# Deeper expert-weight ring (9 to 11 slots) with slots split over freed SBUF areas, three result buffers instead of four, and the loads re-ordered to match

A Trainium2 kernel in raw Bass, reviewed for correctness before it was run.

## The reference

~~~python
import jax
import jax.numpy as jnp
from jax import lax
import numpy as np
D_MODEL = 1024
BATCH = 1
SEQ = 1024
DEPTH = 1
N_MIXERS = 4
GROUP_W = D_MODEL // N_MIXERS
D_MIX = N_MIXERS * GROUP_W
NORM_EPS = 1e-6
POOL_WINDOWS = (2, 4, 8, 16)
POOL_CG = GROUP_W // 4
HEAD_DIM = 64
ATT_HEADS = GROUP_W // HEAD_DIM
ATT_KV_HEADS = 2
ATT_WINDOW = 128
ATT_BLOCK = 128
CONV_W = 3
RWKV_HEAD = 64
RWKV_HEADS = GROUP_W // RWKV_HEAD
LORA_W = 32
LORA_A = 32
LORA_V = 32
LORA_G = 64
RWKV_GN_EPS = 64e-5
N_A = GROUP_W
N_B = (ATT_HEADS + 2 * ATT_KV_HEADS) * HEAD_DIM
N_C = 3 * GROUP_W
N_D = 3 * GROUP_W + LORA_W + LORA_A + LORA_G
N_IN = N_A + N_B + N_C + N_D
N_GROUPS = 4
EXP_PER_GROUP = 8
N_EXPERTS = N_GROUPS * EXP_PER_GROUP
TOP_K_IN_GROUP = 2
D_EXPERT = 128
kernel_name = 'hybrid_parallel_heads_hmoe'
def rms_norm(x, g):
    xf = x.astype(jnp.float32)
    y = xf * lax.rsqrt(jnp.mean(xf * xf, axis=-1, keepdims=True) + NORM_EPS)
    return (y * g.astype(jnp.float32)).astype(x.dtype)
def pool_mixer(u, w_pool, scale):
    B, T, _ = u.shape
    uf = u.astype(jnp.float32).reshape(B, T, len(POOL_WINDOWS), POOL_CG)
    cs = jnp.cumsum(uf, axis=1)
    count = jnp.arange(1, T + 1, dtype=jnp.float32)[None, :, None]
    diffs = []
    for j, w in enumerate(POOL_WINDOWS):
        cj = cs[:, :, j]
        prev = jnp.pad(cj, ((0, 0), (w, 0), (0, 0)))[:, :T]
        diffs.append((cj - prev) / jnp.minimum(count, w) - uf[:, :, j])
    d = jnp.stack(diffs, axis=2)
    y = jnp.einsum('btgc,gce->btge', d, w_pool.astype(jnp.float32)).reshape(B, T, GROUP_W)
    return (y * scale.astype(jnp.float32)).astype(u.dtype)
def swa_sink_attention(q, k, v, sinks):
    B, T, H, hd = q.shape
    KVH = k.shape[2]
    G = H // KVH
    nb = T // ATT_BLOCK
    f32 = jnp.float32
    qb = q.astype(f32).reshape(B, nb, ATT_BLOCK, KVH, G, hd) * (hd ** -0.5)
    def band(z):
        zp = jnp.pad(z.astype(f32), ((0, 0), (ATT_BLOCK, 0), (0, 0), (0, 0)))
        zp = zp.reshape(B, nb + 1, ATT_BLOCK, KVH, hd)
        return jnp.concatenate([zp[:, :-1], zp[:, 1:]], axis=2)
    kb, vb = band(k), band(v)
    s = jnp.einsum('bnqhgd,bnkhd->bnhgqk', qb, kb)
    qi = jnp.arange(ATT_BLOCK)[:, None]
    ki = jnp.arange(2 * ATT_BLOCK)[None, :]
    dist = qi + ATT_BLOCK - ki
    kpos = (jnp.arange(nb)[:, None, None] - 1) * ATT_BLOCK + ki
    valid = (dist >= 0) & (dist < ATT_WINDOW) & (kpos >= 0)
    slopes = (2.0 ** (-8.0 * jnp.arange(1, H + 1, dtype=f32) / H)).reshape(KVH, G)
    s = s - slopes[:, :, None, None] * dist.astype(f32)
    s = jnp.where(valid[None, :, None, None], s, -jnp.inf)
    sink = sinks.astype(f32).reshape(KVH, G)[None, None, :, :, None, None]
    m = jnp.maximum(jnp.max(s, axis=-1, keepdims=True), sink)
    p = jnp.exp(s - m)
    p = p / (jnp.sum(p, axis=-1, keepdims=True) + jnp.exp(sink - m))
    o = jnp.einsum('bnhgqk,bnkhd->bnqhgd', p, vb)
    return o.reshape(B, T, H * hd).astype(q.dtype)
def short_gated_conv(bg, cg, xin, conv_w):
    z = cg * xin
    y = lax.conv_general_dilated(z, conv_w[:, None, :], window_strides=(1,),
                                 padding=[(CONV_W - 1, 0)],
                                 dimension_numbers=('NWC', 'WIO', 'NWC'),
                                 feature_group_count=GROUP_W)
    return bg * y
def rwkv7_time_mix(p, v_first, mu, w0, w2, a0, a2, g2, k_k, k_a, r_k, ln_g, ln_b, v_res):
    f32 = jnp.float32
    B, T, _ = p.shape
    H, N = RWKV_HEADS, RWKV_HEAD
    p = p.astype(f32)
    prev = jnp.pad(p, ((0, 0), (1, 0), (0, 0)))[:, :-1]
    z = p + (prev - p) * mu.astype(f32)
    cuts = [GROUP_W, 2 * GROUP_W, 3 * GROUP_W, 3 * GROUP_W + LORA_W, 3 * GROUP_W + LORA_W + LORA_A]
    r, k, v, wd, ad, gd = jnp.split(z, cuts, axis=-1)
    w = -jax.nn.softplus(-(w0.astype(f32) + jnp.tanh(wd) @ w2.astype(f32))) - 0.5
    decay = jnp.exp(-jnp.exp(w))
    a = jax.nn.sigmoid(a0.astype(f32) + ad @ a2.astype(f32))
    g = jax.nn.sigmoid(gd) @ g2.astype(f32)
    if v_res is None:
        v_first = v
    else:
        v0, v1, v2 = v_res
        v = v + (v_first - v) * jax.nn.sigmoid(v0.astype(f32) + (v @ v1.astype(f32)) @ v2.astype(f32))
    def heads(t):
        return t.reshape(B, T, H, N)
    kk = heads(k * k_k.astype(f32))
    kk = kk / jnp.maximum(jnp.sqrt(jnp.sum(kk * kk, axis=-1, keepdims=True)), 1e-12)
    k = k * (1.0 + (a - 1.0) * k_a.astype(f32))
    def step(S, inp):
        r_t, w_t, k_t, v_t, kk_t, a_t = inp
        sa = jnp.einsum('bhij,bhj->bhi', S, -kk_t)
        S = (S * w_t[:, :, None, :] + sa[..., :, None] * (kk_t * a_t)[:, :, None, :]
             + v_t[..., :, None] * k_t[..., None, :])
        return S, jnp.einsum('bhij,bhj->bhi', S, r_t)
    def tm(t):
        return jnp.moveaxis(heads(t), 1, 0)
    S0 = jnp.zeros((B, H, N, N), f32)
    _, y = lax.scan(step, S0, (tm(r), tm(decay), tm(k), tm(v), jnp.moveaxis(kk, 1, 0), tm(a)))
    y = jnp.moveaxis(y, 0, 1)
    mean = jnp.mean(y, axis=-1, keepdims=True)
    var = jnp.mean(jnp.square(y - mean), axis=-1, keepdims=True)
    y = ((y - mean) * lax.rsqrt(var + RWKV_GN_EPS)).reshape(B, T, GROUP_W)
    y = y * ln_g.astype(f32) + ln_b.astype(f32)
    bonus = (jnp.sum(heads(r * k * r_k.astype(f32)), axis=-1, keepdims=True) * heads(v)).reshape(B, T, GROUP_W)
    return (y + bonus) * g, v_first
def hier_moe(h, w_grp, b_grp, w_exp, b_exp, w_gate, w_up, w_down):
    B, T, D = h.shape
    f32 = jnp.float32
    hf = h.reshape(B * T, D)
    grp_prob = jax.nn.softmax((hf @ w_grp).astype(f32) + b_grp.astype(f32), axis=-1)
    gp, gi = lax.top_k(grp_prob, 1)
    exp_logits = ((hf @ w_exp).astype(f32) + b_exp.astype(f32)).reshape(-1, N_GROUPS, EXP_PER_GROUP)
    in_grp = jnp.take_along_axis(exp_logits, gi[:, :, None], axis=1)[:, 0]
    ev, ei = lax.top_k(in_grp, TOP_K_IN_GROUP)
    wts = jax.nn.softmax(ev, axis=-1) * gp
    eidx = gi * EXP_PER_GROUP + ei
    gates = jnp.einsum('nk,nke->ne', wts, jax.nn.one_hot(eidx, N_EXPERTS, dtype=f32))
    hg = jnp.einsum('nd,edf->nef', hf, w_gate)
    hu = jnp.einsum('nd,edf->nef', hf, w_up)
    act = jax.nn.silu(hg) * hu * gates[:, :, None].astype(h.dtype)
    y = jnp.einsum('nef,efd->nd', act, w_down)
    return y.reshape(B, T, D)
def setup_inputs(seed: int = 0) -> dict:
    key = jax.random.key(seed)
    keys = jax.random.split(key, 48)
    counter = [0]
    f32 = jnp.float32
    L, D = DEPTH, D_MODEL
    def nxt():
        kk = keys[counter[0]]
        counter[0] += 1
        return kk
    def nrm(shape, scale):
        return jax.random.normal(nxt(), shape, f32) * scale
    def unif(shape, lo, hi):
        return jax.random.uniform(nxt(), shape, f32, lo, hi)
    return {
        'x': nrm((BATCH, SEQ, D), 1.0),
        'c': nrm((BATCH, D), 1.0),
        'w_ada': nrm((L, D, 6 * D), 0.5 * D ** -0.5),
        'b_ada': nrm((L, 6 * D), 0.02),
        'norm1_g': 1.0 + nrm((L, D), 0.05),
        'norm2_g': 1.0 + nrm((L, D), 0.05),
        'w_in': nrm((L, D, N_IN), D ** -0.5),
        'w_out': nrm((L, D_MIX, D), D_MIX ** -0.5),
        'pool_w': nrm((L, len(POOL_WINDOWS), POOL_CG, POOL_CG), POOL_CG ** -0.5),
        'pool_scale': unif((L, GROUP_W), 0.5, 1.5),
        'attn_sinks': nrm((L, ATT_HEADS), 0.5),
        'conv_w': nrm((L, CONV_W, GROUP_W), CONV_W ** -0.5),
        'rwkv_mu': unif((L, N_D), 0.0, 1.0),
        'rwkv_w0': unif((L, GROUP_W), -6.0, -0.5),
        'rwkv_w2': nrm((L, LORA_W, GROUP_W), 0.5 * LORA_W ** -0.5),
        'rwkv_a0': nrm((L, GROUP_W), 0.1),
        'rwkv_a2': nrm((L, LORA_A, GROUP_W), 0.5 * LORA_A ** -0.5),
        'rwkv_g2': nrm((L, LORA_G, GROUP_W), LORA_G ** -0.5),
        'rwkv_k_k': 0.85 + nrm((L, GROUP_W), 0.05),
        'rwkv_k_a': 1.0 + nrm((L, GROUP_W), 0.05),
        'rwkv_r_k': nrm((L, GROUP_W), 0.1),
        'rwkv_ln_g': 1.0 + nrm((L, GROUP_W), 0.05),
        'rwkv_ln_b': nrm((L, GROUP_W), 0.02),
        'rwkv_v0': nrm((L - 1, GROUP_W), 0.1),
        'rwkv_v1': nrm((L - 1, GROUP_W, LORA_V), GROUP_W ** -0.5),
        'rwkv_v2': nrm((L - 1, LORA_V, GROUP_W), 0.5 * LORA_V ** -0.5),
        'moe_w_grp': nrm((L, D, N_GROUPS), D ** -0.5),
        'moe_b_grp': nrm((L, N_GROUPS), 0.01),
        'moe_w_exp': nrm((L, D, N_EXPERTS), D ** -0.5),
        'moe_b_exp': nrm((L, N_EXPERTS), 0.01),
        'moe_w_gate': nrm((L, N_EXPERTS, D, D_EXPERT), D ** -0.5),
        'moe_w_up': nrm((L, N_EXPERTS, D, D_EXPERT), D ** -0.5),
        'moe_w_down': nrm((L, N_EXPERTS, D_EXPERT, D), D_EXPERT ** -0.5),
        'final_g': 1.0 + nrm((D,), 0.05),
    }
def reference(x, c, w_ada, b_ada, norm1_g, norm2_g, w_in, w_out, pool_w, pool_scale, attn_sinks,
              conv_w, rwkv_mu, rwkv_w0, rwkv_w2, rwkv_a0, rwkv_a2, rwkv_g2, rwkv_k_k, rwkv_k_a,
              rwkv_r_k, rwkv_ln_g, rwkv_ln_b, rwkv_v0, rwkv_v1, rwkv_v2, moe_w_grp, moe_b_grp,
              moe_w_exp, moe_b_exp, moe_w_gate, moe_w_up, moe_w_down, final_g):
    B, T, _ = x.shape
    cond = jax.nn.silu(c)
    v_first = None
    for l in range(DEPTH):
        mod = cond @ w_ada[l] + b_ada[l]
        sh1, sc1, gt1, sh2, sc2, gt2 = [m[:, None, :] for m in jnp.split(mod, 6, axis=-1)]
        h = rms_norm(x, norm1_g[l]) * (1.0 + sc1) + sh1
        p = h @ w_in[l]
        pa, pb, pc, pd = jnp.split(p, [N_A, N_A + N_B, N_A + N_B + N_C], axis=-1)
        ya = pool_mixer(pa, pool_w[l], pool_scale[l])
        q, k, v = jnp.split(pb, [ATT_HEADS * HEAD_DIM, (ATT_HEADS + ATT_KV_HEADS) * HEAD_DIM], axis=-1)
        yb = swa_sink_attention(q.reshape(B, T, ATT_HEADS, HEAD_DIM),
                                k.reshape(B, T, ATT_KV_HEADS, HEAD_DIM),
                                v.reshape(B, T, ATT_KV_HEADS, HEAD_DIM), attn_sinks[l])
        bg, cg, xin = jnp.split(pc, 3, axis=-1)
        yc = short_gated_conv(bg, cg, xin, conv_w[l])
        v_res = None if l == 0 else (rwkv_v0[l - 1], rwkv_v1[l - 1], rwkv_v2[l - 1])
        yd, v_first = rwkv7_time_mix(pd, v_first, rwkv_mu[l], rwkv_w0[l], rwkv_w2[l], rwkv_a0[l],
                                     rwkv_a2[l], rwkv_g2[l], rwkv_k_k[l], rwkv_k_a[l], rwkv_r_k[l],
                                     rwkv_ln_g[l], rwkv_ln_b[l], v_res)
        y = jnp.concatenate([ya, yb, yc, yd.astype(x.dtype)], axis=-1) @ w_out[l]
        x = x + gt1 * y
        h2 = rms_norm(x, norm2_g[l]) * (1.0 + sc2) + sh2
        x = x + gt2 * hier_moe(h2, moe_w_grp[l], moe_b_grp[l], moe_w_exp[l], moe_b_exp[l],
                               moe_w_gate[l], moe_w_up[l], moe_w_down[l])
    return rms_norm(x, final_g)
_drawn_inputs = setup_inputs
def setup_inputs(seed=0):
    import zlib
    import numpy as np
    out = dict(_drawn_inputs(seed))
    spreads = {}
    factors = {'norm2_g': 3.069,
     'attn_sinks': 8.0,
     'rwkv_w2': 8.0,
     'rwkv_a0': 8.0,
     'rwkv_a2': 2.999,
     'rwkv_k_k': 7.026,
     'rwkv_k_a': 7.224,
     'rwkv_ln_g': 8.0,
     'rwkv_ln_b': 8.0,
     'moe_b_grp': 8.0,
     'moe_b_exp': 8.0}
    for name, (base, spread) in spreads.items():
        noise = np.random.default_rng([zlib.crc32(name.encode()), seed]).standard_normal(out[name].shape)
        drawn = base * np.exp(spread * noise) if base else spread * noise
        out[name] = jnp.asarray(drawn.astype(out[name].dtype))
    for name, factor in factors.items():
        out[name] = (out[name] * factor).astype(out[name].dtype)
    return out
~~~

## The kernel before

This version passed the check below.

Parts that the change does not touch are left out, as marked.

~~~python
from contextlib import ExitStack
import math
import numpy as np
import concourse.bass as bass
from concourse import mybir
F32 = mybir.dt.float32
I32 = mybir.dt.int32
U32 = mybir.dt.uint32
ALU = mybir.AluOpType
ACT = mybir.ActivationFunctionType
AX = mybir.AxisListType
ds = bass.ds
P = 128
D = 1024
T = 1024
KD = D // P
NT = T // P
HD = 64
CH = 64
PAD = 16
TW = T + PAD
EPS = 1e-6
GN_EPS = 64e-5
E = 32
GROUPS = 4
EPG = E // GROUPS
FE = 128
CAP = P
OVT = (2 * T - 1) // CAP
TURN = [(i % GROUPS) * EPG + i // GROUPS for i in range(E)]
TILES = E + OVT
RING = 9
BUF = 4
OOB = 1 << 20
NONE = 4 * T
NEG = -1e30
B_R, B_K, B_V, B_LORA, B_POOL, B_Q, B_KEY, B_VAL, B_BG, B_CG, B_XI = 0, 2, 4, 6, 7, 9, 11, 12, 13, 15, 17
NB = 19
ORDER = [B_Q, B_Q + 1, B_KEY, B_VAL, B_POOL, B_POOL + 1, *range(B_BG, NB), *range(B_R, B_POOL)]
N_ATT, N_POOL, N_CONV = 4, 6, 12
MIXED = range(N_CONV, NB)
SLOT0 = 5
COL_POOL, COL_ATT, COL_CONV, COL_RWKV = 0, 256, 768, 1536
ZB = 7
R_ADA, R_G1, R_G2, R_MU, R_W0, R_A0, R_KK, R_KA, R_RK, R_LNG, R_LNB, R_PS, R_CW, NR = \
    0, 48, 56, 64, 71, 73, 75, 77, 79, 81, 83, 85, 87, 93
M_SH1, M_SC1, M_GT1, M_SH2, M_SC2, M_GT2 = 0, 8, 16, 24, 32, 40
TURNS = NT // 2
ROOT = 1.0 / math.isqrt(D)
assert math.isqrt(D) ** 2 == D
def front_norm(m):
    return (1, 2, 4, 6)[m]
def tail_norm(m):
    return (3, 5, 7, 8)[m]
class Chain:
    def __init__(self, eng, sem):
        self.eng, self.sem, self.base, self.n, self.loop = eng, sem, 0, 0, None
    def at(self):
        return self.base + self.n if self.loop is None else self.loop[0] * self.loop[1] + (self.base + self.n)
    def note(self, ins):
        ins.then_inc(self.sem, 1)
        self.n += 1
    def wait(self):
        self.eng.wait_ge(self.sem, self.at())
    def step(self, ins):
        self.note(ins)
        self.wait()
    def enter(self, reg, per):
        self.base, self.n, self.loop = self.base + self.n, 0, (reg, per)
    def leave(self, turns):
        per = self.loop[1]
        assert self.n == per, (self.n, per)
        self.base, self.n, self.loop = self.base + per * turns, 0, None
def build(nc, w, out):
    ctx = ExitStack()
    with ctx:
        def sb(name, shape, dt=F32):
            return ctx.enter_context(nc.sbuf_tensor(name, shape, dt))
        def sem(name):
            return ctx.enter_context(nc.semaphore(name))
        PS = [ctx.enter_context(nc.psum_tensor(f"bank{i}", [P, 512], F32)) for i in range(8)]
        xn2_d = nc.dram_tensor("xn2_d", [T, D], F32, kind="Internal")
        y_d = nc.dram_tensor("y_d", [T, D], F32, kind="Internal")
        far_d = nc.dram_tensor("far_d", [OVT * CAP, 2], I32, kind="Internal")
        REG_P = sb("REG_P", [P, NB * TW])
        REG_W = sb("REG_W", [P, 15360])
        REG_Y = sb("REG_Y", [P, 8192])
        def area(reg, at, *shape):
            n = int(np.prod(shape))
            v = reg[:, at:at + n]
            names = "abcd"[:len(shape)]
            if len(shape) > 1:
                v = v.rearrange(f"p ({' '.join(names)}) -> p {' '.join(names)}", **dict(zip(names, shape)))
            return v, at + n
        pT = REG_P[:, :].rearrange("p (b t) -> p b t", b=NB)
        hT, o = area(REG_W, 0, KD, T)
        A_ATT = o
        xsq, o = area(REG_W, o, 2, D)
        xin, _ = area(REG_Y, 0, NT, D)
        A_WIN = 15360 - 2 * KD * P
        win, _ = area(REG_W, A_WIN, 2, KD, P)
        ada, _ = area(REG_P, 0, 4, KD, 512)
        yT = REG_Y[:, :].rearrange("p (k t) -> p k t", k=KD)
        qz, o = area(REG_W, A_ATT, 4, P)
        vs, o = area(REG_W, o, 2 * P)
        vt, o = area(REG_W, o, 2, 2, P)
        sc, o = area(REG_W, o, 2, 4, 2 * P)
        assert o <= A_WIN
        ptT, _ = area(REG_Y, 7 * T, 4, 2, P)
        pm1, pm2 = pT[:, B_CG], pT[:, B_XI]
        acb, o = area(REG_Y, 6 * T, 2, 256)
        assert o <= 7 * T
        adb, _ = area(REG_P, 0, 2, KD, 256)
        acc, o = area(REG_P, 4 * KD * 512, 4, 512)
        mskf, o = area(REG_P, o, 2, P)
        lmf, o = area(REG_P, o, 6, P)
        disti, o = area(REG_P, o, 2 * P)
        disti = disti.bitcast(I32)
        assert o <= NB * TW
        pmd = yT[:, 0:2, :]
        W2 = 2 * P
        lw, o = area(REG_W, 0, 2, W2)
        Lc, o = area(REG_W, o, 2, W2)
        Lm, o = area(REG_W, o, 2, W2)
        Pc, o = area(REG_W, o, 2, W2)
        aa, o = area(REG_W, o, 2, W2)
        kkr, o = area(REG_W, o, 2, W2)
        sq, o = area(REG_W, o, 2, W2)
        sqt, o = area(REG_W, o, 2, W2)
        lt, o = area(REG_W, o, W2)
        KR, o = area(REG_W, o, 2, 2, W2)
        Bt, o = area(REG_W, o, 2, W2)
        Kt, o = area(REG_W, o, 2, W2)
        rk, o = area(REG_W, o, 2, W2)
        yb, o = area(REG_W, o, 2, W2)
        gg, o = area(REG_W, o, 3, 2, W2)
        assert o <= 9216
        wo_a, o = area(REG_W, 9216, KD - 2, D)
        assert o == 15360
        Pm, iP = Lm, Lc
        HB = (2, 4)
        bt, o = area(REG_P, TW * 7, 2, 4 * HD)
        kt, o = area(REG_P, o, 2, 4 * HD)
        vt_, o = area(REG_P, o, 2, 4 * HD)
        wk, o = area(REG_P, o, 8, 2, HD)
        uz, o = area(REG_P, o, 8, 2, HD)
        ab, o = area(REG_P, o, 8, 2, HD)
        ak, o = area(REG_P, o, 8, 2, HD)
        xx, o = area(REG_P, o, 8, HD)
        xT, o = area(REG_P, o, 8, HD)
        t1, o = area(REG_P, o, 8, HD)
        bl, o = area(REG_P, o, 2, 8, HD)
        re_, o = area(REG_P, o, 2, 2, 2, HD)
        bon, o = area(REG_P, o, 2, 2, W2)
        assert o <= NB * TW - 2 * D
        wo_b, _ = area(REG_P, NB * TW - 2 * D, 2, D)
        def wo_at(k, h):
            return wo_a[:, k, h * 512:(h + 1) * 512] if k < KD - 2 else wo_b[:, k - (KD - 2), h * 512:(h + 1) * 512]
        def zt(b0, b1, m):
            return pT[:, b0:b1, PAD + m * W2:PAD + (m + 1) * W2]
        x1, o = area(REG_P, 0, NT, D)
        xn2, o = area(REG_P, o, 2, D)
        h2T, o = area(REG_P, o, KD, P)
        assert o <= NB * TW - 2 * D
        SLOT = 2 * KD * FE + D
        places = [(REG_W, 0), (REG_W, SLOT), (REG_W, 2 * SLOT), (REG_P, NT * D + SLOT), (REG_P, NT * D + 2 * SLOT),
                  (REG_W, 3 * SLOT), (REG_W, 4 * SLOT), (REG_P, NT * D), (REG_P, 4 * D)]
        assert SLOT == 3 * D and 3 * SLOT <= 9216 and 5 * SLOT <= 15360 and NT * D + 3 * SLOT <= NB * TW - 2 * D
        wg, wu, wd = [], [], []
        for reg, at in places:
            w_, o = area(reg, at, 2, KD * FE)
            wg.append(w_[:, 0])
            wu.append(w_[:, 1])
            wd.append(area(reg, o, D)[0])
        xg2, o = area(REG_Y, 0, 2, D)
        xt, o = area(REG_Y, o, 2, KD, P)
        yo2, o = area(REG_Y, o, 2, D)
        xg = [xg2[:, 0], xg2[:, 1], x1[:, 0], x1[:, 1]]
        yo = [yo2[:, 0], yo2[:, 1], x1[:, 2], x1[:, 3]]
        th, o = area(REG_Y, o, 2, P)
        a1, o = area(REG_Y, o, 2, P)
        ac, o = area(REG_Y, o, 2, P)
        fg, o = area(REG_Y, o, D)
        o = NT * D + 3 * SLOT
        rt = {}
        for name, shape in (("cmp", (E * OVT,)), ("tmp", (2 * NT, E)), ("nov", (E,)), ("ci", (E,)), ("ob", (E,)),
                            ("obs", (2 * NT,)), ("far", (2 * NT,))):
            rt[name], o = area(REG_P, o, *shape)
        assert o <= NB * TW
        fsq, _ = area(REG_W, 0, 2, D)
        ident = sb("ident", [P, P])
        bones = sb("bones", [P, P])
        tri = sb("tri", [P, P])
        ones = sb("ones", [P, P])
        msk = sb("msk", [P, 2, CH])
        lmask = sb("lmask", [P, 6, CH])
        identq = sb("identq", [P, CH])
        cen = sb("cen", [P, P])
        om = sb("om", [P, ZB])
        pend = sb("pend", [P, 2, 2, 4])
        adist = sb("adist", [P, 2 * P])
        sel = sb("sel", [8, 4, P])
        rmask = sb("rmask", [P, 512])
        rc16 = sb("rc16", [P, 2, PAD])
        cnti = sb("cnti", [P, PAD], I32)
        mhalf = sb("mhalf", [P, 8])
        prow = sb("prow", [NR, P])
        pc = sb("pc", [P, NR])
        pq = sb("pq", [P, 3, KD])
        pw = sb("pw", [P, 2, P])
        lor = sb("lor", [P, 256])
        wr = sb("wr", [P, KD, GROUPS + E])
        rbias = sb("rbias", [P, GROUPS + E])
        sink = sb("sink", [P, 4])
        cc = sb("cc", [P, KD])
        ct = sb("ct", [P, KD])
        mod = sb("mod", [P, 48])
        s1 = sb("s1", [P, KD])
        s2 = sb("s2", [P, KD])
        hp = sb("hp", [P, 8])
        brk = sb("brk", [P, 2, P])
        gtb = sb("gtb", [P, 2, D])
        diag = sb("diag", [P, 2, P])
        b0 = sb("b0", [P, 2])
        ss = sb("ss", [P, 3, NT])
        rs = sb("rs", [P, 3, NT])
        mx = sb("mx", [P, 4])
        nm = sb("nm", [P, 4])
        es = sb("es", [P, 4])
        sm = sb("sm", [P, 4])
        rd = sb("rd", [P, 4])
        nrm = sb("nrm", [P, 8])
        nrp = sb("nrp", [P, 8])
        nrT = sb("nrT", [8, P])
        S = sb("S", [P, 5, 2, HD])
        G = sb("G", [P, 2, 2, 2, HD])
        lg = sb("lg", [P, GROUPS + E])
        oh = sb("oh", [P, 2, NT, E])
        ohs = sb("ohs", [P, E])
        ohsum = sb("ohsum", [P, E])
        place = sb("place", [P, 2, NT])
        gates = sb("gates", [P, 2, NT])
        gsum = sb("gsum", [P, NT])
        gap = sb("gap", [P, NT])
        top = sb("top", [P, 6])
        key = sb("key", [P, E])
        xm = sb("xm", [P, 2, E])
        pen = sb("pen", [P, GROUPS])
        gexp = sb("gexp", [P, GROUPS])
        hots = sb("hots", [P, 2, 2, E])
        lanes = sb("lanes", [P, 2, CAP])
# ... lines 252 to 254 left out
        i32 = sb("i32", [P, E])
        thr = sb("thr", [P, OVT])
        left = sb("left", [P, NT])
        rowd = sb("rowd", [P, 2 * NT, 2], I32)
# ... lines 259 to 262 left out
        junk = sb("junk", [P, 1])
        eidt = sb("eidt", [P, OVT], I32)
        out_row = sb("out_row", [P, 2 * NT], I32)
        def eid_view(i):
            return eidt[0:1, ds(i, 1)]
        def mskb():
            return msk[:, :, :].rearrange("p a t -> p (a t)").unsqueeze(1).to_broadcast([P, 4, 2 * CH])
        def identb(n):
            return identq[:, :].unsqueeze(1).to_broadcast([P, n, CH])
        v = {n: w[n] for n in w}
        xd = v["x"].rearrange("b t d -> (b t) d")
        outd = out.rearrange("b t d -> (b t) d")
        names = ("ld_c ld_prm ld_misc const_ready sel_ready chain_pool chain_dve  "
# ... lines 276 to 281 left out
                 "w_ops w_tok w_tka w_abp w_ab w_akp w_ak w_bl w_x1 w_xp w_xa w_xta w_t1p w_t1 w_x2p w_x2t w_w1p w_w1 w_uzp w_uz "
                 "w_rgp w_G w_re w_pre w_hp w_S w_yp w_y w_bonp w_bon w_yT "
                 "wo_ld xr_ld op_ps op_x1 op_xn op_tp op_ta op_td op_lg wo_sc far_tab "
                 "rt_pos  rt_hot far_ld rt_ld rt_n "
                 " m_tx m_xa m_xd m_gu m_th m_act m_dn m_yd "
                 "ov_w "
                 "rt_c rt_e1 rt_e2 rt_oh f_go ov_go st_x1 f_ss f_o").split()
        s = {n: sem(n) for n in names}
        s_ada = [sem(f"ld_ada{i}") for i in range(4)]
        s_win = [sem(f"ld_win{i}") for i in range(2)]
        s_w = [sem(f"ld_expert{i}") for i in range(RING - NT // 2)] + [sem(f"ld_x_then_expert{i}") for i in range(NT // 2)]
        s_x = s_w[RING - NT // 2:]
        def w_loads(u, n):
            return 48 * n + (16 if u >= RING - NT // 2 else 0)
        s_gx = [sem(f"gathered{i}") for i in range(BUF)]
        s_sc = [sem(f"scattered{i}") for i in range(BUF)]
        s_st = [sem(f"st_xn2_{i}") for i in range(2)]
        s_fo = sem("st_out")
        block = ctx.enter_context(nc.Block())
        ada_v = v["w_ada"].rearrange("l (p k) n -> (l p) k n", k=KD)
        win_v = v["w_in"].rearrange("l (k p) n -> (l p) k n", p=P)
        wo_v = v["w_out"].rearrange("l (k p) n -> (l p) k n", p=P)
        wg_v = v["moe_w_gate"].rearrange("l e (p k) f -> p (l e) (k f)", k=KD)
        wu_v = v["moe_w_up"].rearrange("l e (p k) f -> p (l e) (k f)", k=KD)
        wd_v = v["moe_w_down"].rearrange("l e f d -> f (l e) d")
        @block.sync
        def _(sp):
            def row(n, r, k):
                return sp.dma_start(prow[r:r + k, :], v[n])
            sp.dma_start(cc[:, :], v["c"].rearrange("b (p k) -> (b p) k", k=KD)).then_inc(s["ld_c"], 16)
            def load_ada(b):
# ... lines 313 to 328 left out
            def load_win(i):
                b, u = ORDER[i], i % 2
                if B_Q <= b < B_KEY:
                    for n in range(2):
                        c0 = COL_ATT + (b - B_Q + 2 * n) * HD
                        sp.dma_start(win[:, u, :, n * HD:(n + 1) * HD], win_v[:, :, c0:c0 + HD]).then_inc(s_win[u], 16)
                    return
                if b < B_POOL:
                    c0 = COL_RWKV + b * P
# ... lines 338 to 354 left out
            sp.dma_start(lor[64:128, :], v["rwkv_g2"][0]).then_inc(s["ld_misc"], 16)
            sp.dma_start(sink[:, :], v["attn_sinks"].to_broadcast([P, 4])).then_inc(s["ld_misc"], 16)
            sp.dma_start(rbias[:, 0:GROUPS], v["moe_b_grp"].to_broadcast([P, GROUPS])).then_inc(s["ld_misc"], 16)
            sp.dma_start(rbias[:, GROUPS:], v["moe_b_exp"].to_broadcast([P, E])).then_inc(s["ld_misc"], 16)
            sp.dma_start(wr[:, :, 0:GROUPS], v["moe_w_grp"].rearrange("l (p k) n -> (l p) k n", k=KD)).then_inc(s["ld_misc"], 16)
            sp.dma_start(wr[:, :, GROUPS:], v["moe_w_exp"].rearrange("l (p k) n -> (l p) k n", k=KD)).then_inc(s["ld_misc"], 16)
            sp.dma_start(pq[:, 0:2], v["b_ada"][:, 3 * D:5 * D].rearrange("l (a p k) -> (l p) a k", p=P, k=KD)).then_inc(s["ld_misc"], 16)
            sp.dma_start(pq[:, 2], v["norm2_g"].rearrange("l (p k) -> (l p) k", k=KD)).then_inc(s["ld_misc"], 16)
            for i in range(2):
                sp.dma_start(gtb[:, i], v["b_ada"][:, (2 + 3 * i) * D:(3 + 3 * i) * D].to_broadcast([P, D])).then_inc(s["ld_misc"], 16)
            sp.wait_ge(s["acc_ready"], 4)
            for i in range(2, NB):
                sp.wait_ge(s["proj_ps"], i - 1)
                load_win(i)
# ... lines 369 to 375 left out
            sp.wait_ge(s["sel_ready"], 1)
            sp.dma_start(far_d.rearrange("(p t) c -> p t c", t=OVT), tbl[:, 0:OVT, :]).then_inc(s["far_ld"], 16)
            sp.wait_ge(s["w_bon"], TURNS)
            sp.wait_ge(s["w_tok"], 4 * TURNS)
            for j in range(NT - 1):
                sp.dma_start(x1[:, j], xd[j * P:(j + 1) * P, :]).then_inc(s["xr_ld"], 16)
            sp.wait_ge(s["xr_ld"], 16 * (NT - 1))
            sp.wait_ge(s["w_yT"], TURNS)
            sp.dma_start(x1[:, NT - 1], xd[(NT - 1) * P:, :]).then_inc(s["xr_ld"], 16)
            def load_expert(u, e, done):
                for dst, src in ((wg[u], wg_v), (wu[u], wu_v), (wd[u], wd_v)):
                    if isinstance(e, int):
                        sp.dma_start(dst, src[:, e]).then_inc(done, 16)
                    else:
                        sp.dma_start(dst.unsqueeze(1), src[:, ds(e, 1)]).then_inc(done, 16)
            for e in range(5):
                load_expert(e, TURN[e], s_w[e])
            def store_tile(j):
                sp.wait_ge(s["op_xn"], j + 1)
                sp.dma_start(xn2_d[j * P:(j + 1) * P, :], xn2[:, j % 2]).then_inc(s_st[j % 2], 16)
                sp.dma_start(y_d[j * P:(j + 1) * P, :], x1[:, j]).then_inc(s["st_x1"], 16)
            for j in range(NT - 1):
                store_tile(j)
            sp.wait_ge(s["op_ps"], NT)
            load_expert(5, TURN[5], s_w[5])
            load_expert(6, TURN[6], s_w[6])
            store_tile(NT - 1)
            sp.wait_ge(s["op_lg"], NT)
            sp.wait_ge(s["st_x1"], 16 * NT)
            for n in range(2):
                sp.wait_ge(s_st[n], 16 * NT // 2)
            for b in range(2):
                sp.wait_ge(s_gx[b], 16)
            load_expert(7, TURN[7], s_w[7])
            load_expert(8, TURN[8], s_w[8])
            sp.dma_start(fg, v["final_g"].rearrange("(o n) -> o n", o=1).to_broadcast([P, D])).then_inc(s["xr_ld"], 16)
            for e in range(RING, E):
                sp.wait_ge(s["m_dn"], e - RING + 1)
                load_expert(e % RING, TURN[e], s_w[e % RING])
                if e == E - 2:
                    sp.wait_ge(s["far_tab"], 16 * 2 * NT)
                    sp.dma_start(tbl[:, E:TILES, :], far_d.rearrange("(t p) c -> p t c", p=P)).then_inc(s["far_ld"], 16)
            sp.wait_ge(s["rt_n"], 1)
            n_ov = sp.value_load(idy[0:1, 0:1], min_val=1, max_val=OVT)
            with sp.Fori(0, n_ov) as i:
                sp.wait_ge(s["ov_go"], i + 1)
                e = sp.value_load(eid_view(i), min_val=0, max_val=E - 1)
                load_expert(0, e, s["ov_w"])
            sp.wait_ge(s["f_go"], 1)
            for j in range(NT):
                sp.dma_start(x1[:, j], y_d[j * P:(j + 1) * P, :]).then_inc(s_w[j], 16)
            for j in range(NT):
                sp.wait_ge(s["f_o"], j + 1)
                sp.dma_start(outd[j * P:(j + 1) * P, :], x1[:, j]).then_inc(s_fo, 16)
            sp.wait_ge(s_fo, 16 * NT)
        @block.gpsimd
        def _(gp):
            ch = Chain(gp, s["chain_pool"])
# ... lines 434 to 453 left out
            for j in range(NT):
                rstd(j, 0)
                gp.wait_ge(s["rstd_ready"], j + 1)
                if j >= 2:
                    gp.wait_ge(s["hT_tr"], j - 1)
                gp.affine_select(out=diag[:, j % 2], in_=rs[:, 0, j:j + 1].to_broadcast([P, P]), compare_op=ALU.is_equal,
                                 fill=0.0, base=0, pattern=[[-1, P]], channel_multiplier=1).then_inc(s["xn_ready"], 1)
            keep(tri[:, :], ones[:, :], [[1, P]], -1, -1)
# ... lines 462 to 511 left out
            for c in range(2):
                u = pT[:, B_POOL + c]
                src, dst, steps = u, pm1, 2 + 2 * c
                for n in range(steps):
                    sh = 1 << n
                    ch.step(gp.tensor_tensor(dst[:, PAD:], src[:, PAD:], src[:, PAD - sh:TW - sh], ALU.add))
                    if n >= steps - 2:
                        h = n - (steps - 2)
# ... lines 520 to 527 left out
            def turn(m):
                for l in range(1, 6):
                    if l == 1:
                        gp.wait_ge(s["w_ab"], 2 * m + 2)
                    elif l >= 3:
                        gp.wait_ge(s["w_t1p"], 10 * m + 2 * (l - 2))
                    gp.tensor_tensor(bl[:, l % 2], ab[:, :, 0, :], lmask[:, l:l + 1, :].to_broadcast([P, 8, CH]), ALU.mult)\
                        .then_inc(s["w_bl"], 1)
                    if l == 2 and m > 0:
# ... lines 537 to 540 left out
                    if l < 5:
                        k, h = 2 * m + (l - 1) // 2, (l - 1) % 2
                        gp.tensor_tensor(wo_at(k, h), wo_at(k, h), gtb[:, 0, h * 512:(h + 1) * 512], ALU.mult).then_inc(s["wo_sc"], 1)
                if m + 1 < TURNS:
                    norm_power(front_norm(m + 1))
# ... lines 546 to 556 left out
            def pause():
                ch.note(gp.tensor_tensor(junk[:, :], mhalf[:, 0:1], mhalf[:, 0:1], ALU.mult))
            def rows_of(tile, col, count=None):
                if isinstance(tile, int):
                    return tbl[:, tile, 0:1]
                row_ = gp.snap(tile)
                ch.step(gp.tensor_copy(idx[:, col:col + 1], tbl[:, ds(row_, 1), 0:1].rearrange("p o f -> p (o f)")))
                if count is not None:
                    gp.wait_ge(s["m_yd"], count)
                pause()
                return idx[:, col:col + 1]
            def gather(tile, b):
                at = rows_of(tile, 0)
                gp.indirect_dma_start(out=xg[b], out_offset=None, in_=xn2_d[:, :],
                                      in_offset=bass.IndirectOffsetOnAxis(ap=at, axis=0),
                                      bounds_check=last_row, oob_is_err=False).then_inc(s_gx[b], 16)
            def scatter_add(at, b):
                gp.indirect_dma_start(out=y_d[:, :], out_offset=bass.IndirectOffsetOnAxis(ap=at, axis=0),
                                      in_=yo[b], in_offset=None, bounds_check=last_row,
                                      oob_is_err=False, compute_op=ALU.add).then_inc(s_sc[b], 16)
            def far_scatter(a):
                gp.indirect_dma_start(out=far_d[:, :], out_offset=bass.IndirectOffsetOnAxis(ap=far_at[:, a:a + 1], axis=0),
                                      in_=rowd[:, a, :], in_offset=None, bounds_check=OVT * CAP - 1,
                                      oob_is_err=False).then_inc(s["far_tab"], 16)
            for e in range(2):
                gather(TURN[e], e)
            gp.wait_ge(s["st_x1"], 16 * NT)
            for e in range(2, BUF):
                gather(TURN[e], e)
            def gather_behind(e):
                if e + BUF < E:
                    gp.wait_ge(s["m_tx"], e + 1)
                    gather(TURN[e + BUF], e % BUF)
            for e in range(3):
                gather_behind(e)
            for e in range(E):
                gp.wait_ge(s["m_yd"], e + 1)
                scatter_add(rows_of(TURN[e], 0), e % BUF)
                gather_behind(e + 3)
                if e + BUF == E:
                    gp.wait_ge(s["far_ld"], 32)
                    gp.wait_ge(s["m_tx"], E - BUF + 1)
                    gather(E, 0)
                if e == 2:
                    gp.wait_ge(s["rt_n"], 2)
                    gp.wait_ge(s["far_ld"], 16)
                if 2 <= e < 2 + 2 * NT:
                    far_scatter(e - 2)
                if e == (E - 1) // RING * RING:
                    gp.sem_inc(s["ov_go"], 1)
            for b in range(BUF):
                gp.wait_ge(s_sc[b], 16 * E // BUF)
            n_ov = gp.value_load(idy[0:1, 0:1], min_val=1, max_val=OVT)
            with gp.Fori(0, n_ov) as i:
                ch.enter(i, 4)
                scatter_add(rows_of(i + E, 1, i + (E + 1)), 0)
                gp.wait_ge(s_sc[0], i * 16 + 16 * (E // BUF + 1))
                gather(i + (E + 1), 0)
                gp.sem_inc(s["ov_go"], 1)
            gp.sem_inc(s["f_go"], 1)
            for i in range(NT // 2):
                gp.wait_ge(s["f_ss"], i + 1)
                at = slice(2 * i, 2 * i + 2)
                gp.tensor_tensor(rs[:, 2, at], ss[:, 2, at], mhalf[:, 0:2], ALU.pow).then_inc(s["rstd_ready"], 1)
        @block.tensor
        def _(pe):
            def mm(o_, l, r, start=True, stop=True):
                return pe.matmul(o_, l, r, start=start, stop=stop, skip_group_check=True)
            def columns(out_, sums, n):
                for q in range(n):
                    last = mm(out_[:, q:q + 1], sums[:, q * P:(q + 1) * P], ones[:, 0:1])
                return last
            def x_columns(j):
                pe.wait_ge(s["xn_ready"], j + 1)
# ... lines 631 to 773 left out
            for c in range(2):
# ... lines 775 to 780 left out
                project(1 - c, 32 * (9 + c), 16 + c)
            pe.wait_ge(s["proj_act"], NB)
            pe.wait_ge(s["proj_dve"], NB)
            pe.wait_ge(s["pool_y"], 4)
            def hb(h):
# ... lines 786 to 1084 left out
            ex_t(1, 1, 16)
            ex_gu(0, 0, 0, wsem=s_w[0], wcount=w_loads(0, 1), wait_free=False)
            for e in range(1, E):
                if e + 1 < E:
                    ex_t(e + 1, (e + 1) % BUF, 16 * ((e + 1) // BUF + 1))
                ex_gu(e, e % 2, e % RING, wsem=s_w[e % RING], wcount=w_loads(e % RING, e // RING + 1), wait_free=e >= 2)
                ex_dn(e - 1, (e - 1) % 2, (e - 1) % RING, wait_free=e >= 3)
            ex_dn(E - 1, (E - 1) % 2, (E - 1) % RING)
            pe.wait_ge(s["rt_n"], 1)
# ... lines 1094 to 1100 left out
        def _(act):
# ... lines 1102 to 1288 left out
            for j in range(NT):
                act.wait_ge(s["op_x1"], j + 1)
                if j >= 2:
                    act.wait_ge(s_st[j % 2], 16 * (j // 2))
                fn(xn2[:, j % 2], x1[:, j], ACT.Square, scale=ROOT, accum_out=ss[:, 1, j:j + 1]).then_inc(s["ss_ready"], 1)
                act.wait_ge(s["op_tp"], j + 1)
                if j >= 1:
# ... lines 1296 to 1320 left out
            for j in range(NT):
                act.wait_ge(s_w[j], w_loads(j, len(range(j, E, RING))) + 16)
                if j >= 2:
                    act.wait_ge(s["ss_ready"], 2 * NT + j - 1)
                fn(fsq[:, j % 2], x1[:, j], ACT.Square, scale=ROOT, accum_out=ss[:, 2, j:j + 1]).then_inc(s["ss_ready"], 1)
        @block.vector
        def _(dve):
# ... lines 1328 to 1502 left out
            dve.wait_ge(s["att_y"], NT)
            dve.wait_ge(s["proj_act"], NB)
            dve.wait_ge(s["proj_dve"], NB)
            dve.memset(ct[:, :], 0.0).then_inc(s["w_go"], 1)
            dve.wait_ge(s["w_go"], 1)
# ... lines 1508 to 1561 left out
            def turn(m):
# ... lines 1563 to 1598 left out
                for c in range(2):
                    wait("w_rgp", 2, c + 1)
                    tt(G[:, :, c].rearrange("p n q d -> p n q d"), PS[2 + c][:, 256:512].rearrange("p (n q d) -> p n q d", n=2, q=2),
                       identq[:, :].unsqueeze(1).unsqueeze(1).to_broadcast([P, 2, 2, CH]), ALU.add).then_inc(s["w_G"], 1)
                    tt(re_[:, :, :, c, :], PS[2 + c][:, 0:256].rearrange("p (n q t) -> p n q t", n=2, q=2),
                       KR.rearrange("p q a (n c t) -> p a n q c t", n=2, c=2)[:, 1, :, :, c, :], ALU.add).then_inc(s["w_re"], 1)
# ... lines 1605 to 1635 left out
            finished(TURNS - 1)
            dve.wait_ge(s["xr_ld"], 16 * (NT - 1))
            def modulated(dst, count, tr, done, bank=5):
                dve.wait_ge(s[tr], count)
# ... lines 1640 to 1643 left out
            def summed_rows(j):
                dve.wait_ge(s["op_ps"], j + 1)
                if j == NT - 1:
                    dve.wait_ge(s["xr_ld"], 16 * NT)
                for h in range(2):
                    last = tt(x1[:, j, h * 512:(h + 1) * 512], PS[2 * (j % 2) + h][:, :], x1[:, j, h * 512:(h + 1) * 512], ALU.add)
# ... lines 1650 to 1660 left out
            def choices(j):
# ... lines 1662 to 1665 left out
                ch.step(tt(xm[:, 0].rearrange("p (g e) -> p g e", e=EPG), lg[:, GROUPS:].rearrange("p (g e) -> p g e", e=EPG),
                           pen[:, :].unsqueeze(2).to_broadcast([P, GROUPS, EPG]), ALU.add))
                first_top(xm[:, 0], E, 1, lambda a, b: ts(oh[:, 0, j], a, b, None, ALU.is_ge))
                ch.step(stt(xm[:, 1], oh[:, 0, j], 10 * NEG, xm[:, 0], ALU.mult, ALU.add))
# ... lines 1670 to 1716 left out
            dve.wait_ge(s["rt_pos"], 2 * NT + 1)
            cmp = rt["cmp"].rearrange("p (e i) -> p e i", i=OVT)
            ch.step(tt(cmp, PS[6][:, 128:128 + E].unsqueeze(2).to_broadcast([P, E, OVT]),
                       thr[:, :].unsqueeze(1).to_broadcast([P, E, OVT]), ALU.is_gt))
            ch.step(dve.tensor_reduce(rt["nov"], cmp, AX.X, ALU.add))
            ch.step(dve.tensor_tensor_scan(rt["ci"], ones[:, 0:E], rt["nov"], 0.0, ALU.mult, ALU.add))
            ch.note(tt(rt["ob"], rt["ci"], rt["nov"], ALU.subtract))
            cm2 = rt["cmp"].rearrange("p (i e) -> p i e", e=E)
            ch.step(tt(cm2, rt["ci"].unsqueeze(1).to_broadcast([P, OVT, E]),
                       i32[:, 0:OVT].unsqueeze(2).to_broadcast([P, OVT, E]), ALU.is_le))
            ch.step(dve.tensor_reduce(thr[:, :], cm2, AX.X, ALU.add))
            ch.note(ts(eidt[:, :], thr[:, :], float(E - 1), None, ALU.min))
            ts(idy[:, 0:1], rt["ci"][:, E - 1:E], 1.0, None, ALU.max).then_inc(s["rt_n"], 1)
            places = place[:, :, :].rearrange("p n j -> p (n j)")
            ch.step(tt(rt["tmp"], oh[:, :, :, :].rearrange("p n j e -> p (n j) e"), rt["ob"].unsqueeze(1).to_broadcast([P, 2 * NT, E]),
                       ALU.mult))
            ch.note(dve.tensor_reduce(rt["obs"], rt["tmp"], AX.X, ALU.add))
            ch.note(ts(rt["far"], places, float(CAP), float(OOB), ALU.is_lt, ALU.mult))
            ch.note(dve.tensor_copy(rowd[:, :, 1].bitcast(F32), gates[:, :, :].rearrange("p n j -> p (n j)")))
            ch.wait()
            ch.step(stt(rt["obs"], rt["obs"], float(CAP), places, ALU.mult, ALU.add))
            stt(far_at[:, :], rt["obs"], float(-CAP), rt["far"], ALU.add, ALU.add).then_inc(s["rt_n"], 1)
            def gate(e):
                if isinstance(e, int):
                    return tbl[:, e, 1:2].bitcast(F32)
                return tbl[:, ds(e, 1), 1:2].rearrange("p o f -> p (o f)").bitcast(F32)
            def hidden(e, par, pre="m_", free=True):
                dve.wait_ge(s[pre + "th"], e + 1)
                ch.step(stt(a1[:, par, :], th[:, par, :], 1.0, PS[2 + par][:, 0:P], ALU.add, ALU.mult))
                if free:
                    dve.wait_ge(s[pre + "dn"], e - 1)
                stt(ac[:, par, :], a1[:, par, :], 0.5, PS[2 + par][:, P:2 * P], ALU.mult, ALU.mult).then_inc(s[pre + "act"], 1)
            def result(e, par, pre="m_"):
                b = e % BUF if isinstance(e, int) else 0
                dve.wait_ge(s[pre + "dn"], e + 1)
                if isinstance(e, int) and e >= BUF:
                    dve.wait_ge(s_sc[b], 16 * (e // BUF))
                for h in range(2):
                    last = stt(yo[b][:, h * 512:(h + 1) * 512], PS[4 + 2 * par + h][:, :], gate(TURN[e] if isinstance(e, int) else e), gtb[:, 1, h * 512:(h + 1) * 512],
                               ALU.mult, ALU.mult)
                last.then_inc(s[pre + "yd"], 1)
            modulated(xt[:, 0], 1, "m_tx", "m_xd", 1)
            for e in range(E):
                if e + 1 < E:
                    modulated(xt[:, (e + 1) % 2], e + 2, "m_tx", "m_xd", 1)
                hidden(e, e % 2, free=e >= 2)
                if e == 3:
                    dve.wait_ge(s["st_x1"], 16 * NT)
                if e >= 1:
                    result(e - 1, (e - 1) % 2)
            result(E - 1, (E - 1) % 2)
            dve.wait_ge(s["far_ld"], 32)
            n_ov = dve.value_load(idy[0:1, 0:1], min_val=1, max_val=OVT)
            with dve.Fori(0, n_ov) as i:
                ch.enter(i, 1)
                modulated(xt[:, 0], i + (E + 1), "m_tx", "m_xd", 1)
                hidden(i + E, 0, free=False)
                dve.wait_ge(s_sc[0], 16 * E // BUF)
                result(i + E, 0)
            dve.wait_ge(s["xr_ld"], 16 * (NT + 1))
            def root_args(i):
                dve.wait_ge(s["ss_ready"], 2 * NT + 2 * i + 2)
                at = slice(2 * i, 2 * i + 2)
                ts(ss[:, 2, at], ss[:, 2, at], EPS, None, ALU.add).then_inc(s["f_ss"], 1)
            root_args(0)
            for i in range(NT // 2):
                if i + 1 < NT // 2:
                    root_args(i + 1)
                dve.wait_ge(s["rstd_ready"], 2 * NT + i + 1)
                for j in (2 * i, 2 * i + 1):
                    stt(x1[:, j], x1[:, j], rs[:, 2, j:j + 1], fg, ALU.mult, ALU.mult).then_inc(s["f_o"], 1)
_INS = ["x", "c", "w_ada", "b_ada", "norm1_g", "norm2_g", "w_in", "w_out", "pool_w", "pool_scale", "attn_sinks", "conv_w",
        "rwkv_mu", "rwkv_w0", "rwkv_w2", "rwkv_a0", "rwkv_a2", "rwkv_g2", "rwkv_k_k", "rwkv_k_a", "rwkv_r_k", "rwkv_ln_g",
        "rwkv_ln_b", "moe_w_grp", "moe_b_grp", "moe_w_exp", "moe_b_exp", "moe_w_gate", "moe_w_up", "moe_w_down", "final_g"]
def kernel(**inputs):
    import numpy as _np
# ... lines 1793 to 1797 left out
    for name in _INS:
        a = _np.ascontiguousarray(inputs[name])
        arrays[f"in_{name}"] = a
        args[name] = nc.dram_tensor(f"in_{name}", a.shape, _mybir.dt.from_np(a.dtype), kind="ExternalInput").ap()
    out = nc.dram_tensor("out_dram", (1, T, D), F32, kind="ExternalOutput").ap()
    build(nc, args, out)
    r = _run(nc, [arrays], core_ids=[0])
    return r.results[0]["out_dram"]
~~~

## The change

The change lets the MoE phase prefetch more expert weights by growing the ring from 9 to 11 slots. Two of the slots are no longer contiguous: their gate, up and down thirds go into areas that are dead by then, namely residual tiles, the tail of `REG_P`, the tail of `REG_Y`, the RWKV state `S`/`G` and the first gate row `gtb[:, 0]`. Result buffers drop from four to three so that `x1[:, 3]` can hold weights. Slot 7 is loaded early, after the last output tile is stored but before the router logits finish, and `final_g` moves into `gtb[:, 0]` once slot 10 has been used for the last time.

~~~diff
--- before.py
+++ after.py
@@ -28,10 +28,11 @@
 CAP = P
 OVT = (2 * T - 1) // CAP
 TURN = [(i % GROUPS) * EPG + i // GROUPS for i in range(E)]
 TILES = E + OVT
-RING = 9
+RING = 11
 BUF = 4
+RES = 3
 OOB = 1 << 20
 NONE = 4 * T
 NEG = -1e30
 B_R, B_K, B_V, B_LORA, B_POOL, B_Q, B_KEY, B_VAL, B_BG, B_CG, B_XI = 0, 2, 4, 6, 7, 9, 11, 12, 13, 15, 17
@@ -84,8 +85,10 @@
         far_d = nc.dram_tensor("far_d", [OVT * CAP, 2], I32, kind="Internal")
         REG_P = sb("REG_P", [P, NB * TW])
         REG_W = sb("REG_W", [P, 15360])
         REG_Y = sb("REG_Y", [P, 8192])
+        REG_S = sb("REG_S", [P, 5 * 2 * HD + 2 * 2 * 2 * HD])
+        gtb = sb("gtb", [P, 2, D])
         def area(reg, at, *shape):
             n = int(np.prod(shape))
             v = reg[:, at:at + n]
             names = "abcd"[:len(shape)]
@@ -162,32 +165,39 @@
         xn2, o = area(REG_P, o, 2, D)
         h2T, o = area(REG_P, o, KD, P)
         assert o <= NB * TW - 2 * D
         SLOT = 2 * KD * FE + D
-        places = [(REG_W, 0), (REG_W, SLOT), (REG_W, 2 * SLOT), (REG_P, NT * D + SLOT), (REG_P, NT * D + 2 * SLOT),
-                  (REG_W, 3 * SLOT), (REG_W, 4 * SLOT), (REG_P, NT * D), (REG_P, 4 * D)]
+        RT = NT * D + 3 * SLOT
+        RT_LEN = E * OVT + 2 * NT * E + 2 * E + E + 2 * 2 * NT
+        RES_END = 6 * D + 6 * P
+        def joined(reg, at):
+            return [(reg, at), (reg, at + D), (reg, at + 2 * D)]
+        places = [joined(REG_W, 0), joined(REG_W, SLOT), joined(REG_W, 2 * SLOT), joined(REG_P, NT * D + SLOT),
+                  joined(REG_P, NT * D + 2 * SLOT), joined(REG_W, 3 * SLOT), joined(REG_W, 4 * SLOT),
+                  [(REG_P, 3 * D), (REG_Y, RES_END), (REG_S, 0)], joined(REG_P, NT * D), joined(REG_P, 4 * D),
+                  [(REG_P, 7 * D), (REG_P, RT + RT_LEN), (gtb[:, 0], 0)]]
+        assert KD * FE == D and RT + RT_LEN + D <= NB * TW
         assert SLOT == 3 * D and 3 * SLOT <= 9216 and 5 * SLOT <= 15360 and NT * D + 3 * SLOT <= NB * TW - 2 * D
         wg, wu, wd = [], [], []
-        for reg, at in places:
-            w_, o = area(reg, at, 2, KD * FE)
-            wg.append(w_[:, 0])
-            wu.append(w_[:, 1])
-            wd.append(area(reg, o, D)[0])
+        for thirds in places:
+            for weights, (reg, at) in zip((wg, wu, wd), thirds):
+                weights.append(area(reg, at, D)[0])
         xg2, o = area(REG_Y, 0, 2, D)
         xt, o = area(REG_Y, o, 2, KD, P)
         yo2, o = area(REG_Y, o, 2, D)
         xg = [xg2[:, 0], xg2[:, 1], x1[:, 0], x1[:, 1]]
-        yo = [yo2[:, 0], yo2[:, 1], x1[:, 2], x1[:, 3]]
+        yo = [yo2[:, 0], yo2[:, 1], x1[:, 2]]
         th, o = area(REG_Y, o, 2, P)
         a1, o = area(REG_Y, o, 2, P)
         ac, o = area(REG_Y, o, 2, P)
-        fg, o = area(REG_Y, o, D)
-        o = NT * D + 3 * SLOT
+        assert o == RES_END and o + D <= 8 * D
+        fg = gtb[:, 0]
+        o = RT
         rt = {}
         for name, shape in (("cmp", (E * OVT,)), ("tmp", (2 * NT, E)), ("nov", (E,)), ("ci", (E,)), ("ob", (E,)),
                             ("obs", (2 * NT,)), ("far", (2 * NT,))):
             rt[name], o = area(REG_P, o, *shape)
-        assert o <= NB * TW
+        assert o == RT + RT_LEN
         fsq, _ = area(REG_W, 0, 2, D)
         ident = sb("ident", [P, P])
         bones = sb("bones", [P, P])
         tri = sb("tri", [P, P])
@@ -218,9 +228,8 @@
         s1 = sb("s1", [P, KD])
         s2 = sb("s2", [P, KD])
         hp = sb("hp", [P, 8])
         brk = sb("brk", [P, 2, P])
-        gtb = sb("gtb", [P, 2, D])
         diag = sb("diag", [P, 2, P])
         b0 = sb("b0", [P, 2])
         ss = sb("ss", [P, 3, NT])
         rs = sb("rs", [P, 3, NT])
@@ -231,10 +240,10 @@
         rd = sb("rd", [P, 4])
         nrm = sb("nrm", [P, 8])
         nrp = sb("nrp", [P, 8])
         nrT = sb("nrT", [8, P])
-        S = sb("S", [P, 5, 2, HD])
-        G = sb("G", [P, 2, 2, 2, HD])
+        S, o = area(REG_S, 0, 5, 2, HD)
+        G, o = area(REG_S, o, 2, 2, 2, HD)
         lg = sb("lg", [P, GROUPS + E])
         oh = sb("oh", [P, 2, NT, E])
         ohs = sb("ohs", [P, E])
         ohsum = sb("ohsum", [P, E])
@@ -293,9 +302,9 @@
         s_x = s_w[RING - NT // 2:]
         def w_loads(u, n):
             return 48 * n + (16 if u >= RING - NT // 2 else 0)
         s_gx = [sem(f"gathered{i}") for i in range(BUF)]
-        s_sc = [sem(f"scattered{i}") for i in range(BUF)]
+        s_sc = [sem(f"scattered{i}") for i in range(RES)]
         s_st = [sem(f"st_xn2_{i}") for i in range(2)]
         s_fo = sem("st_out")
         block = ctx.enter_context(nc.Block())
         ada_v = v["w_ada"].rearrange("l (p k) n -> (l p) k n", k=KD)
@@ -399,23 +408,26 @@
             sp.wait_ge(s["op_ps"], NT)
             load_expert(5, TURN[5], s_w[5])
             load_expert(6, TURN[6], s_w[6])
             store_tile(NT - 1)
+            sp.wait_ge(s["st_x1"], 16 * (NT - 1))
+            load_expert(7, TURN[7], s_w[7])
             sp.wait_ge(s["op_lg"], NT)
             sp.wait_ge(s["st_x1"], 16 * NT)
             for n in range(2):
                 sp.wait_ge(s_st[n], 16 * NT // 2)
             for b in range(2):
                 sp.wait_ge(s_gx[b], 16)
-            load_expert(7, TURN[7], s_w[7])
-            load_expert(8, TURN[8], s_w[8])
-            sp.dma_start(fg, v["final_g"].rearrange("(o n) -> o n", o=1).to_broadcast([P, D])).then_inc(s["xr_ld"], 16)
+            for e in range(8, RING):
+                load_expert(e, TURN[e], s_w[e])
             for e in range(RING, E):
                 sp.wait_ge(s["m_dn"], e - RING + 1)
                 load_expert(e % RING, TURN[e], s_w[e % RING])
                 if e == E - 2:
                     sp.wait_ge(s["far_tab"], 16 * 2 * NT)
                     sp.dma_start(tbl[:, E:TILES, :], far_d.rearrange("(t p) c -> p t c", p=P)).then_inc(s["far_ld"], 16)
+            sp.wait_ge(s["m_dn"], E - 4)
+            sp.dma_start(fg, v["final_g"].rearrange("(o n) -> o n", o=1).to_broadcast([P, D])).then_inc(s["xr_ld"], 16)
             sp.wait_ge(s["rt_n"], 1)
             n_ov = sp.value_load(idy[0:1, 0:1], min_val=1, max_val=OVT)
             with sp.Fori(0, n_ov) as i:
                 sp.wait_ge(s["ov_go"], i + 1)
@@ -590,9 +602,9 @@
             for e in range(3):
                 gather_behind(e)
             for e in range(E):
                 gp.wait_ge(s["m_yd"], e + 1)
-                scatter_add(rows_of(TURN[e], 0), e % BUF)
+                scatter_add(rows_of(TURN[e], 0), e % RES)
                 gather_behind(e + 3)
                 if e + BUF == E:
                     gp.wait_ge(s["far_ld"], 32)
                     gp.wait_ge(s["m_tx"], E - BUF + 1)
@@ -601,17 +613,17 @@
                     gp.wait_ge(s["rt_n"], 2)
                     gp.wait_ge(s["far_ld"], 16)
                 if 2 <= e < 2 + 2 * NT:
                     far_scatter(e - 2)
-                if e == (E - 1) // RING * RING:
+                if e == E - 5:
                     gp.sem_inc(s["ov_go"], 1)
-            for b in range(BUF):
-                gp.wait_ge(s_sc[b], 16 * E // BUF)
+            for b in range(RES):
+                gp.wait_ge(s_sc[b], 16 * len(range(b, E, RES)))
             n_ov = gp.value_load(idy[0:1, 0:1], min_val=1, max_val=OVT)
             with gp.Fori(0, n_ov) as i:
                 ch.enter(i, 4)
                 scatter_add(rows_of(i + E, 1, i + (E + 1)), 0)
-                gp.wait_ge(s_sc[0], i * 16 + 16 * (E // BUF + 1))
+                gp.wait_ge(s_sc[0], i * 16 + 16 * (len(range(0, E, RES)) + 1))
                 gather(i + (E + 1), 0)
                 gp.sem_inc(s["ov_go"], 1)
             gp.sem_inc(s["f_go"], 1)
             for i in range(NT // 2):
@@ -1746,12 +1758,12 @@
                 if free:
                     dve.wait_ge(s[pre + "dn"], e - 1)
                 stt(ac[:, par, :], a1[:, par, :], 0.5, PS[2 + par][:, P:2 * P], ALU.mult, ALU.mult).then_inc(s[pre + "act"], 1)
             def result(e, par, pre="m_"):
-                b = e % BUF if isinstance(e, int) else 0
+                b = e % RES if isinstance(e, int) else 0
                 dve.wait_ge(s[pre + "dn"], e + 1)
-                if isinstance(e, int) and e >= BUF:
-                    dve.wait_ge(s_sc[b], 16 * (e // BUF))
+                if isinstance(e, int) and e >= RES:
+                    dve.wait_ge(s_sc[b], 16 * (e // RES))
                 for h in range(2):
                     last = stt(yo[b][:, h * 512:(h + 1) * 512], PS[4 + 2 * par + h][:, :], gate(TURN[e] if isinstance(e, int) else e), gtb[:, 1, h * 512:(h + 1) * 512],
                                ALU.mult, ALU.mult)
                 last.then_inc(s[pre + "yd"], 1)
@@ -1770,9 +1782,9 @@
             with dve.Fori(0, n_ov) as i:
                 ch.enter(i, 1)
                 modulated(xt[:, 0], i + (E + 1), "m_tx", "m_xd", 1)
                 hidden(i + E, 0, free=False)
-                dve.wait_ge(s_sc[0], 16 * E // BUF)
+                dve.wait_ge(s_sc[0], 16 * len(range(0, E, RES)))
                 result(i + E, 0)
             dve.wait_ge(s["xr_ld"], 16 * (NT + 1))
             def root_args(i):
                 dve.wait_ge(s["ss_ready"], 2 * NT + 2 * i + 2)
~~~

## The check

The check is the build for the chip, then a run in the instruction-level simulator with its race detector on. The run must end, and the outputs must be finite and agree with the reference within bounds. The ways it can end:

A. it passes
B. a data race: two accesses to the same memory (SBUF, PSUM or DRAM) that nothing orders, a PSUM bank conflict among them
C. a semaphore race: a wait that different increments can meet, or an increment or clear that is not ordered with a wait and can change what the wait sees
D. deadlock or hang: instructions wait on each other for ever, whether the build finds the cycle, the simulator stops, or the run times out
E. NaN or inf turns up in an output or on the way
F. wrong values: finite, but they differ from the reference by more than the check allows
G. a read of memory that was never written or still holds another tile's data, or an access out of bounds
H. the build refuses the kernel: no space, an operand or instruction that the hardware rules do not allow, or a check of the builder such as low-precision accumulation
I. the chip stops the program with an error

## The review, before the run

**Geometry.** SLOT is 3072, RT is 8192+9216 = 17408 and RT_LEN is 480+512+96+32 = 1120. Slot 10's up third is therefore `REG_P` 18528..19552, inside 19760 and clear of the `rt` tables. RES_END is 6912, so slot 7's up third is `REG_Y` 6912..7936, just past `ac`. `REG_S` holds 640+512 = 1152 columns and the down third needs 1024. Each third is still a `[P, 1024]` view, so the load and matmul shapes are unchanged.

**Dead areas.**
- `yT` and `wo_b` are last read by the output projection, and SP has passed `sp.wait_ge(s["op_ps"], NT)` before it writes there.
- The visible late reads of `gtb[:, 0]` are the Pool scalings that raise `wo_sc`. They should precede `op_ps` through the projection, but PE's wait on `wo_sc` is not shown.
- `S` and `G` belong to the recurrence, and slot 7 is loaded after `op_xn` reaches 8.

**Ring counts.** Expert e waits for `m_dn >= e-10`, which means expert e-11 is finished. Slots 0..9 take three loads and slot 10 takes two. `s_x` is now `s_w[7:]`, and `w_loads` adds 16 there. The final wait for j=7 is 144+16+16 = 176, equal to the x load, nine expert DMAs and the reload.

**Result buffers.** `result(e)` waits `16 * (e // RES)`, which is every earlier scatter from that buffer. The totals are 11, 11 and 10, summing to 32. The overflow waits start from 176 and 192.

Experts that share a token are at least four turns apart in `TURN`. `result(e+3)` already waits for scatter e, so scatter e+4 cannot overlap it on `y_d`. The `st_x1` wait at e == 3 still precedes the first write to `x1[:, 2]`.

**Overflow and final_g.** `ov_go` is raised at e = 27, after slot 0's last expert, 22. `fg` overwrites `gtb[:, 0]` after `m_dn >= 28`, and slot 10's last expert is 21. `far_ld` and `far_tab` still progress, so no cycle appears.

**Least trusted place: the early load of slot 7.** The sequence is `store_tile(NT - 1)`, then `sp.wait_ge(s["st_x1"], 16 * (NT - 1))`, then `load_expert(7, TURN[7], s_w[7])`. The load's gate third overwrites `x1[:, 3]`, which the fourth `st_x1` DMA reads as its source. The wait is meant to say that stores 0 to 6 have finished.

The eighth store is issued before the wait. Any seven of the eight meet it, or a mixture of partial increments.

No other wait on `st_x1` stands in the SP program before slot 7 is issued. The `s_st` waits count the `xn2_d` stores, not the `y_d` stores. `op_xn` is raised by compute that has finished with `x1`, not by the DMA. The full wait, `16 * NT`, comes only after slot 7 has been issued.

The Trainium skill's page "DMA: Bandwidth & Descriptors" says that completion is not FIFO per issuing engine, and that DMAs in flight on one semaphore can fill each other's counts. Issuing all eight from SP therefore does not identify which seven are done.

The rest of the kernel avoids this shape. The residual loads place `sp.wait_ge(s["xr_ld"], 16 * (NT - 1))` before issuing the eighth load, which makes DVE's partial wait exact. The final reloads use one semaphore per tile. Previously `st_x1` was waited on only at its full count.

Waiting for 112 before issuing the last store, or for 128 after it, or giving store 3 its own semaphore, would make it exact. As written, the detector should object to the ambiguous wait, or else to the overwrite of `x1[:, 3]` behind it. It passes only if same-queue DMAs are treated as completing in order.

**Numerics.** The arithmetic is unchanged. Semaphores grow by one net.

Chances: A 22%, B 14%, C 55%, D 3%, E 1%, F 2%, G 1%, H 2%, I 0%.

Forecast: C

## The result

The version failed with a semaphore race.

~~~text
SemaphoreRace: SP (I-225) waits for semaphore $226 st_x1 >= 112, which can be met by SP (I-210) (incremented it to 96), SP (I-213) (incremented it to 112) and also by SP (I-213) (incremented it to 112), SP (I-223) (incremented it to 128): on hardware the wait may pass after either.
~~~

## The repair

A later version passed the same check. Against the failing version:

~~~diff
--- before.py
+++ after.py
@@ -402,20 +402,20 @@
             def store_tile(j):
                 sp.wait_ge(s["op_xn"], j + 1)
                 sp.dma_start(xn2_d[j * P:(j + 1) * P, :], xn2[:, j % 2]).then_inc(s_st[j % 2], 16)
                 sp.dma_start(y_d[j * P:(j + 1) * P, :], x1[:, j]).then_inc(s["st_x1"], 16)
             for j in range(NT - 1):
                 store_tile(j)
             sp.wait_ge(s["op_ps"], NT)
             load_expert(5, TURN[5], s_w[5])
             load_expert(6, TURN[6], s_w[6])
+            sp.wait_ge(s["st_x1"], 16 * (NT - 1))
             store_tile(NT - 1)
-            sp.wait_ge(s["st_x1"], 16 * (NT - 1))
             load_expert(7, TURN[7], s_w[7])
             sp.wait_ge(s["op_lg"], NT)
             sp.wait_ge(s["st_x1"], 16 * NT)
             for n in range(2):
                 sp.wait_ge(s_st[n], 16 * NT // 2)
             for b in range(2):
                 sp.wait_ge(s_gx[b], 16)
             for e in range(8, RING):
                 load_expert(e, TURN[e], s_w[e])
~~~

## Why

**The fault.** The version placed these lines in this order in the SP program:

`store_tile(NT - 1)`
`sp.wait_ge(s["st_x1"], 16 * (NT - 1))`
`load_expert(7, TURN[7], s_w[7])`

Each `store_tile` ends with a `y_d` store that reads `x1[:, j]` and adds 16 to `st_x1`. NT is 8, so the wait asks for 112, the sum of seven stores. It is meant to say that stores 0 to 6 have read their sources. Slot 7's gate third lies at `(REG_P, 3 * D)`, which is `x1[:, 3]`, the source of store 3.

By the time SP reaches the wait it has already issued the eighth store. Up to 128 can arrive, and no wait lies between the seventh and eighth stores that holds until the seventh has finished. A value of 112 therefore no longer says which increments produced it.

The tool's numbers fit this. I-210 raises `st_x1` to 96, which is the sixth store. I-213 raises it to 112, the seventh. I-223 raises it to 128, the eighth, `store_tile(NT - 1)`. The wait I-225 can be met by the pair I-210 and I-213, as intended, or by the pair I-213 and I-223. Of the printed waits on `st_x1`, only the added line asks for 112. The others ask for `16 * NT`, which every store must contribute to.

**The repair.** One line moves: the wait for `16 * (NT - 1)` now stands before `store_tile(NT - 1)`. At that point only stores 0 to 6 have been issued, and their sum is exactly 112. The wait can be met only when all seven have finished in full, store 3 among them.

This cures the fault, because the wait now proves what the load of slot 7 needs. Slot 7 does not need the eighth store. That store reads `x1[:, 7]` and `xn2[:, 1]`, and slot 7 lies in `x1[:, 3]`, the tail of `REG_Y` and `REG_S`. The price is that the last store is issued only after the first seven have landed. No cycle arises, since those seven stores are already issued and need nothing from the eighth.

The repair contains no other change. The eleven-slot ring, the split slots, the three result buffers, the moved `fg` and the overflow counts stay as they were, and the later version passes. None of them causes a failure in this check.

Waiting for `16 * NT` after the last store, or giving store 3 its own semaphore with the counts of the other `st_x1` waits changed to match, should also make the order exact (both not run).

**Not settled.** The message concerns the meaning of the wait. No run shows `x1[:, 3]` overwritten while store 3 still read it. The pairs it names start from 80, so the detector already took stores 0 to 4, store 3 among them, as complete.

## On a chip

Probably not: the Trainium skill's page "DMA: Bandwidth & Descriptors" says that a wait on a semaphore shared by DMAs in flight can pass before an earlier one has landed, but SP gets to this wait only behind ACT's wait for 48 on `s_st[1]`, so tile 5's `xn2_d` store is complete, and by the same page each engine's increment lands only after that engine's earlier writes, store 3's among them. The `y_d` stores that can still be open are 5, 6 and 7, and slot 7 overwrites none of their sources. No run on a chip is shown.

## The review in hindsight

The review was right and named the line. The deciding step was to count what could be outstanding at the wait: "Eight DMAs of 16 can then be outstanding, for a total of 128, and the threshold is 112." It then compared the line with the `xr_ld` loads, where the partial wait stands before the eighth DMA. The repair takes the same form and is the first of the remedies it listed.

One detail is weak. "Stores 0, 1, 2, 4, 5, 6 and 7 also give 112 while store 3 is still reading `x1[:, 3]`" treats each store as one lump that can finish in any order. The page it cites says each engine's increment lands only after that engine's earlier writes. If all the stores spread over the same 16 engines, store 7 cannot be complete while store 3 is wholly missing.

The case that remains is the mixture the review mentions only in passing, and here only among stores 5, 6 and 7. The conclusion that the wait is ambiguous stands.

## What to carry to other kernels

When a wait asks for part of a shared semaphore's total, count every increment that any engine can have issued before the wait passes. If more can arrive than the threshold, and the extra ones are not issued behind a wait for the counted ones, the wait does not say which DMAs finished, even when one engine issued them all. Put the partial wait before the next DMA on that semaphore, wait for the full count, or use one semaphore per buffer. Look for this when a load is moved earlier into memory that earlier stores still read.
